# SwiGLU up-projection's seven-product scheme with weight sums built by accumulating DMAs, separate weight pools, and a paired start of the down-projection

A Trainium2 kernel in Tile, reviewed for correctness before it was run.

## The reference

~~~python
import math
import jax, jax.numpy as jnp
from jax import lax
import numpy as np
D_MODEL = 1024
BATCH = 1
SEQ = 512
DEPTH = 2
N_A = DEPTH // 2
N_B = DEPTH - N_A
MIX_W = D_MODEL
MEM_W = D_MODEL
IN_W = MIX_W + MEM_W
POOL_WINDOWS = (2, 4, 8, 16)
N_POOL = len(POOL_WINDOWS)
POOL_C = MIX_W // N_POOL
DIFF_HEADS = 4
DIFF_HD = 128
DIFF_VD = 2 * DIFF_HD
Q_BLOCK = 128
SUBLN_EPS = 1e-5
ROPE_THETA = 500000.0
ROT_DIM = DIFF_HD // 4
N_MEM = 256
MEM_HEADS = 4
MEM_HD = MEM_W // MEM_HEADS
D_FF = ((8 * D_MODEL // 3 + 255) // 256) * 256
NORM_EPS = 1e-6
kernel_name = "yoco_pool_diffattn_memory_block"
def rmsnorm(x, g, eps=NORM_EPS):
    xf = x.astype(jnp.float32)
    y = xf * lax.rsqrt(jnp.mean(xf * xf, axis=-1, keepdims=True) + eps)
    return (y * g.astype(jnp.float32)).astype(x.dtype)
def rope_tables(seq_len):
    pos = jnp.arange(seq_len, dtype=jnp.float32)
    inv_freq = jnp.power(jnp.float32(ROPE_THETA), -jnp.arange(0, ROT_DIM, 2, dtype=jnp.float32) / ROT_DIM)
    ang = pos[:, None] * inv_freq[None, :]
    ang = jnp.concatenate([ang, ang], axis=-1)
    return jnp.cos(ang), jnp.sin(ang)
def apply_partial_rope(t, cos, sin):
    shp = (1, t.shape[1]) + (1,) * (t.ndim - 3) + (ROT_DIM,)
    c = cos.reshape(shp)
    s = sin.reshape(shp)
    tr = t[..., :ROT_DIM].astype(jnp.float32)
    half = ROT_DIM // 2
    rot = jnp.concatenate([-tr[..., half:], tr[..., :half]], axis=-1)
    return jnp.concatenate([(tr * c + rot * s).astype(t.dtype), t[..., ROT_DIM:]], axis=-1)
def multi_scale_pool(u, w_pool, scale):
    b, s, _ = u.shape
    uf = u.astype(jnp.float32).reshape(b, s, N_POOL, POOL_C)
    csum = lax.cumsum(uf, axis=1)
    t = jnp.arange(s)
    outs = []
    for g, w in enumerate(POOL_WINDOWS):
        cg = csum[:, :, g]
        lagged = jnp.pad(cg, ((0, 0), (w, 0), (0, 0)))[:, :s]
        cnt = jnp.minimum(t + 1, w).astype(jnp.float32)[None, :, None]
        outs.append((cg - lagged) / cnt - uf[:, :, g])
    pooled = jnp.stack(outs, axis=2).astype(u.dtype)
    y = jnp.einsum('bsgc,gce->bsge', pooled, w_pool).reshape(b, s, MIX_W)
    return y * scale
def shared_kv(h, g_kv, w_kv, cos, sin):
    b, s, _ = h.shape
    kv = rmsnorm(h, g_kv) @ w_kv
    k = kv[..., :DIFF_HEADS * 2 * DIFF_HD].reshape(b, s, DIFF_HEADS, 2, DIFF_HD)
    v = kv[..., DIFF_HEADS * 2 * DIFF_HD:].reshape(b, s, DIFF_HEADS, DIFF_VD)
    return apply_partial_rope(k, cos, sin), v
def diff_attention(zq, k, v, lq1, lk1, lq2, lk2, g_sub, lambda_init, cos, sin):
    b, s, _ = zq.shape
    q = apply_partial_rope(zq.reshape(b, s, DIFF_HEADS, 2, DIFF_HD), cos, sin)
    lam = (jnp.exp(jnp.sum(lq1.astype(jnp.float32) * lk1.astype(jnp.float32)))
           - jnp.exp(jnp.sum(lq2.astype(jnp.float32) * lk2.astype(jnp.float32)))
           + lambda_init)
    scale = DIFF_HD ** -0.5
    nblk = s // Q_BLOCK
    qb = q.reshape(b, nblk, Q_BLOCK, DIFF_HEADS, 2, DIFF_HD).transpose(1, 0, 2, 3, 4, 5)
    kpos = jnp.arange(s)
    def one_block(args):
        qi, bi = args
        qpos = bi * Q_BLOCK + jnp.arange(Q_BLOCK)
        sc = jnp.einsum('bqhcd,bkhcd->bhcqk', qi, k).astype(jnp.float32) * scale
        mask = kpos[None, :] <= qpos[:, None]
        sc = jnp.where(mask[None, None, None], sc, -jnp.inf)
        p = jax.nn.softmax(sc, axis=-1)
        a = p[:, :, 0] - lam * p[:, :, 1]
        return jnp.einsum('bhqk,bkhe->bqhe', a.astype(v.dtype), v)
    o = lax.map(one_block, (qb, jnp.arange(nblk)))
    o = o.transpose(1, 0, 2, 3, 4).reshape(b, s, DIFF_HEADS, DIFF_VD)
    o = rmsnorm(o, g_sub, SUBLN_EPS) * (1.0 - lambda_init)
    return o.reshape(b, s, MIX_W)
def memory_attention(zq, mem, g_mem, w_mem_kv):
    b, s, _ = zq.shape
    q = zq.reshape(b, s, MEM_HEADS, MEM_HD)
    kv = rmsnorm(mem, g_mem) @ w_mem_kv
    m = mem.shape[1]
    km = kv[..., :MEM_W].reshape(b, m, MEM_HEADS, MEM_HD)
    vm = kv[..., MEM_W:].reshape(b, m, MEM_HEADS, MEM_HD)
    sc = jnp.einsum('bshd,bmhd->bhsm', q, km).astype(jnp.float32) * (MEM_HD ** -0.5)
    p = jax.nn.softmax(sc, axis=-1)
    o = jnp.einsum('bhsm,bmhd->bshd', p.astype(vm.dtype), vm)
    return o.reshape(b, s, MEM_W)
def swiglu(x, w_gate, w_up, w_down):
    return (jax.nn.silu(x @ w_gate) * (x @ w_up)) @ w_down
def setup_inputs(seed: int = 0) -> dict:
    key = jax.random.key(seed)
    ks = jax.random.split(key, 24)
    f32 = jnp.float32
    def nrm(k, shape, fan_in):
        return jax.random.normal(k, shape, f32) * (fan_in ** -0.5)
    def gain(k, shape):
        return 1.0 + 0.02 * jax.random.normal(k, shape, f32)
    return {
        "x": jax.random.normal(ks[0], (BATCH, SEQ, D_MODEL), f32),
        "mem": jax.random.normal(ks[1], (BATCH, N_MEM, D_MODEL), f32),
        "w_in": nrm(ks[2], (DEPTH, D_MODEL, IN_W), D_MODEL),
        "w_out": nrm(ks[3], (DEPTH, IN_W, D_MODEL), IN_W),
        "g_mix": gain(ks[4], (DEPTH, D_MODEL)),
        "g_ffn": gain(ks[5], (DEPTH, D_MODEL)),
        "w_gate": nrm(ks[6], (DEPTH, D_MODEL, D_FF), D_MODEL),
        "w_up": nrm(ks[7], (DEPTH, D_MODEL, D_FF), D_MODEL),
        "w_down": nrm(ks[8], (DEPTH, D_FF, D_MODEL), D_FF),
        "g_mem": gain(ks[9], (DEPTH, D_MODEL)),
        "w_mem_kv": nrm(ks[10], (DEPTH, D_MODEL, 2 * MEM_W), D_MODEL),
        "pool_w": nrm(ks[11], (N_A, N_POOL, POOL_C, POOL_C), POOL_C),
        "pool_scale": 1.0 + 0.1 * jax.random.normal(ks[12], (N_A, MIX_W), f32),
        "g_kv": gain(ks[13], (D_MODEL,)),
        "w_kv": nrm(ks[14], (D_MODEL, DIFF_HEADS * 2 * DIFF_HD + DIFF_HEADS * DIFF_VD), D_MODEL),
        "lam_q1": 0.1 * jax.random.normal(ks[15], (N_B, DIFF_HD), f32),
        "lam_k1": 0.1 * jax.random.normal(ks[16], (N_B, DIFF_HD), f32),
        "lam_q2": 0.1 * jax.random.normal(ks[17], (N_B, DIFF_HD), f32),
        "lam_k2": 0.1 * jax.random.normal(ks[18], (N_B, DIFF_HD), f32),
        "g_subln": gain(ks[19], (N_B, DIFF_VD)),
        "g_final": gain(ks[20], (D_MODEL,)),
    }
def reference(x, mem, w_in, w_out, g_mix, g_ffn, w_gate, w_up, w_down, g_mem, w_mem_kv,
              pool_w, pool_scale, g_kv, w_kv, lam_q1, lam_k1, lam_q2, lam_k2, g_subln, g_final):
    cos, sin = rope_tables(x.shape[1])
    h = x
    k_sh = None
    v_sh = None
    for i in range(DEPTH):
        z = rmsnorm(h, g_mix[i]) @ w_in[i]
        z_mix = z[..., :MIX_W]
        z_memq = z[..., MIX_W:]
        if i < N_A:
            mix = multi_scale_pool(z_mix, pool_w[i], pool_scale[i])
        else:
            j = i - N_A
            lambda_init = 0.8 - 0.6 * math.exp(-0.3 * i)
            mix = diff_attention(z_mix, k_sh, v_sh, lam_q1[j], lam_k1[j], lam_q2[j], lam_k2[j],
                                 g_subln[j], lambda_init, cos, sin)
        mem_out = memory_attention(z_memq, mem, g_mem[i], w_mem_kv[i])
        h = h + jnp.concatenate([mix, mem_out], axis=-1) @ w_out[i]
        h = h + swiglu(rmsnorm(h, g_ffn[i]), w_gate[i], w_up[i], w_down[i])
        if i == N_A - 1:
            k_sh, v_sh = shared_kv(h, g_kv, w_kv, cos, sin)
    return rmsnorm(h, g_final)
_drawn_inputs = setup_inputs
def setup_inputs(seed=0):
    import zlib
    import numpy as np
    out = dict(_drawn_inputs(seed))
    spreads = {}
    factors = {'g_mix': 3.506,
     'g_ffn': 2.816,
     'g_mem': 8.0,
     'g_kv': 4.97,
     'g_subln': 8.0,
     'g_final': 2.945}
    for name, (base, spread) in spreads.items():
        noise = np.random.default_rng([zlib.crc32(name.encode()), seed]).standard_normal(out[name].shape)
        drawn = base * np.exp(spread * noise) if base else spread * noise
        out[name] = __import__('jax').numpy.asarray(drawn.astype(out[name].dtype))
    for name, factor in factors.items():
        out[name] = (out[name] * factor).astype(out[name].dtype)
    return out
~~~

## The kernel before

This version passed the check below.

Parts that the change does not touch are left out, as marked.

~~~python
import math
from contextlib import ExitStack
import concourse.bass as bass
import concourse.tile as tile
from concourse import mybir
from concourse._compat import with_exitstack
F32 = mybir.dt.float32
F32R = mybir.dt.float32r
BF16 = mybir.dt.bfloat16
I32 = mybir.dt.int32
AF = mybir.ActivationFunctionType
ALU = mybir.AluOpType
AX = mybir.AxisListType
P = 128
D = 1024
S = 512
NM = 256
DFF = 2816
KD = D // P
KF = DFF // P
NT = S // P
HEADS = 4
HD = 128
WINDOWS = (2, 4, 8, 16)
NORM_EPS = 1e-6
SUBLN_EPS = 1e-5
LAMBDA_INIT = 0.8 - 0.6 * math.exp(-0.3 * 1)
G_MIX, G_FFN, G_MEM, G_KV, G_FINAL, G_POOL, G_SUB = 0, 16, 32, 48, 56, 64, 72
N_GAIN = 74
N_SLOT = 41
N_TMP = 9
AHEAD = 2
AHEAD7 = 2
EARLY7 = 2
R_H = 2.5
R_SM = 6.6
R_T = 1.98
R_DP = 4.4
R_DS = 3.84
R_N = 3.78
R_X = 1.4
R_ROPE = 8.68
R_M = 5.5
R_F = 1.6
R_Q = 6.0
R_K = 1.2
R_0 = 27.5
R_A = 4.5
R_B = 3.0
R_N1 = 1.0
OUT = ((0, 1), (2, 3), (4, 5), (6,), (7,))
R_C = 4.5
SECOND = "Q0 k0 q0 k1 v0 q1* v1 Q1 k2 q2* Q2 k3 Q3 q3* v2 v3 K0 h0 h1 h2 V0 h3 h4 K1 V1 h5 K2 V2 K3 a0 a1 a2 V3 a3 h6 h7 b0 b1 b2 b3"
WARM = (256, 256, 256, 256)
FIRST = "q0 q1 k0 i0 i2 i1 o0 k1* v0 o1 v1 i3 o2 k2 q2* o3 k3 v2 q3* v3"
PARTS = 2
START = "x0 p0 x1 x2 x3 p1 x4 x5 s0 r0 x6 x7 s1 w3 r1 s2 s3 r2 r3 s4 s5 s6 s7"
class Pace:
    def __init__(self):
        self.now, self.due = 0.0, {}
    def at(self, event, delay=0.0):
        self.due[event] = self.now + delay
    def when(self, ready):
        return ready if isinstance(ready, float) else self.due.get(ready, math.inf)
    def run(self, tasks):
        tasks = [[t, self.now] for t in tasks]
        while tasks:
            task = next((t for t in tasks if self.when(t[1]) <= self.now), None)
            if task is None:
                self.now = min(self.when(t[1]) for t in tasks)
                assert self.now < math.inf
                continue
            task[1] = self.now
            step = next(task[0], None)
            if step is None:
                tasks.remove(task)
            elif step[0] == "pe":
                self.now += step[1]
                task[1] = self.now
            elif step[0] == "rest":
                task[1] = self.now + step[1]
            elif step[0] == "need":
                task[1] = step[1]
            else:
                tasks.insert(0, [step[1], self.now])
@with_exitstack
def trunk(ctx, tc, xT, memT, w_in, w_out, w_out1, w_gate, w_up, w_down, w_mk, w_mv, pool_w, w_k, w_v,
          gains, lams, c_ident, c_mask, c_rope, c_cnt, out):
    nc = tc.nc
    V, A = nc.vector, nc.scalar
    pace = Pace()
    first_loads = [True]
    const = ctx.enter_context(tc.tile_pool(name="const", bufs=1))
    res = ctx.enter_context(tc.tile_pool(name="res", bufs=1))
    slots = ctx.enter_context(tc.tile_pool(name="slots", bufs=N_SLOT))
    tmp = ctx.enter_context(tc.tile_pool(name="tmp", bufs=N_TMP))
    sml = ctx.enter_context(tc.tile_pool(name="sml", bufs=8))
    ps_mm = ctx.enter_context(tc.tile_pool(name="ps_mm", bufs=4, space=bass.MemoryType.PSUM))
    ps_sc = ctx.enter_context(tc.tile_pool(name="ps_sc", bufs=2, space=bass.MemoryType.PSUM))
    ps_tr = ctx.enter_context(tc.tile_pool(name="ps_tr", bufs=2, space=bass.MemoryType.PSUM))
    def slot(name, shape=(2, S), dtype=F32R, parts=P):
        return slots.tile([parts, *shape], dtype, tag="s", name=name)
    def duo(name):
        t = slot(name)
        return t[:, 0, :], t[:, 1, :]
    def tt(name="t"):
        return tmp.tile([P, S], F32, tag="t", name=name)
    def mmps(name="mm"):
        return ps_mm.tile([P, S], F32, tag="mm", name=name)
    def trps(name="tr"):
        return ps_tr.tile([P, S], F32, tag="tr", name=name)
    def small(n, name):
        return sml.tile([P, n], F32, tag=f"s{n}", name=name)
    f = lambda ap: ap.bitcast(F32)
    def mm(ps, l, r, start, stop, **more):
        tc.keep_in_program_order(nc.tensor.matmul(ps, lhsT=l, rhs=r, start=start, stop=stop, **more))
    def tr(out, in_):
        tc.keep_in_program_order(nc.tensor.transpose(out=out, in_=in_, identity=ident))
    def group(ps, terms, first=True, last=True, **more):
        n = len(terms)
        for i, (l, r) in enumerate(terms):
            mm(ps, l, r, first and i == 0, last and i == n - 1, **more)
            if i % 6 == 5 or i == n - 1:
                yield "pe", (i % 6 + 1) * r.shape[-1] / 2370
    def three(whi, wlo, xhi, xlo):
        return [(whi, xhi), (whi, xlo), (wlo, xhi)]
    def queued(ins):
        if first_loads[0]:
            tc.keep_in_program_order(ins)
    def split(src, hi, lo, scale=None):
        if scale is None:
            queued(A.copy(out=hi, in_=src))
            queued(V.tensor_tensor(out=lo, in0=src, in1=f(hi), op=ALU.subtract))
        else:
            queued(A.activation(out=hi, in_=src, func=AF.Copy, scale=scale))
            queued(V.scalar_tensor_tensor(out=lo, in0=src, scalar=scale, in1=f(hi), op0=ALU.mult, op1=ALU.subtract))
    class Load:
        early = 0
        def __init__(self, src, kt, cols):
            self.src, self.kt, self.cols = src, kt, cols
        def tiles(self):
            self.raw = slot("raw", (self.kt, self.cols), F32)
            self.hi, self.lo = slot("whi", (self.kt, self.cols)), slot("wlo", (self.kt, self.cols))
        def part(self, ks):
            raw, hi, lo = [t[:, ks, :] for t in (self.raw, self.hi, self.lo)]
            nc.sync.dma_start(out=raw, in_=self.src[:, ks, :])
            split(raw, hi, lo)
        def fetch(self):
            pass
        def parts(self):
            self.tiles()
            self.part(slice(0, self.kt))
            return self.hi, self.lo
    plan, loaded, used, fetched = [], [], [0], [0]
    def load_to(n):
        while len(loaded) < min(n, len(plan)):
            i = len(loaded)
            while fetched[0] < len(plan) and fetched[0] <= i + plan[fetched[0]].early:
                plan[fetched[0]].fetch()
                fetched[0] += 1
            loaded.append(plan[i].parts())
    def weights():
        used[0] += 1
        load_to(used[0] + (AHEAD if isinstance(plan[min(used[0], len(plan) - 1)], Load) else AHEAD7))
        return loaded[used[0] - 1]
    def unit(loads, go, need=None):
        plan.extend(x if hasattr(x, "parts") else Load(*x) for x in loads)
        return go, need
    def stream(units):
        for go, need in units:
            if need is not None:
                yield "need", need
            yield from go()
    g_sb = const.tile([P, N_GAIN], F32, name="g_sb")
    nc.scalar.dma_start(out=g_sb, in_=gains)
    def gain(base, k):
        return g_sb[:, base + k:base + k + 1]
    h = [res.tile([P, S], F32, tag=f"h{k}", name=f"h{k}") for k in range(KD)]
    ident = const.tile([P, P], F32, name="ident")
    ident_b = const.tile([P, P], BF16, name="ident_b")
    ones_d = const.tile([P, 2], F32, name="ones_d")
    V.memset(ones_d, 1.0 / D)
    A.copy(out=small(2, "warm"), in_=ones_d)
    idle = tt("idle")
    V.memset(idle, 0.0)
    for n in WARM:
        mm(trps("warm")[:, :n], idle[:, :P], idle[:, :n], True, True)
    class Sums:
        def __init__(self, n=S):
            self.n, self.first, self.acc = n, None, None
        def add(self, t):
            sq = tt("sq")[:, :self.n]
# ... lines 193 to 195 left out
            elif self.acc is None:
                self.acc = tt("acc")[:, :self.n]
                queued(V.tensor_tensor(out=self.acc, in0=self.first, in1=sq, op=ALU.add))
            else:
                queued(V.tensor_tensor(out=self.acc, in0=self.acc, in1=sq, op=ALU.add))
    def columns(acc, n, width, eps, name, more=None):
# ... lines 202 to 205 left out
        y = sml.tile([P, n], F32, tag=f"r{n}", name=name)
        V.tensor_reduce(out=v, in_=ps[:, :n * P].rearrange("p (n t) -> p n t", n=n), axis=AX.X, op=ALU.add)
        if more is None:
            V.tensor_scalar(out=v, in0=v, scalar1=1.0 / width, scalar2=eps, op0=ALU.mult, op1=ALU.add)
        else:
            V.scalar_tensor_tensor(out=v, in0=v, scalar=1.0 / width, in1=more, op0=ALU.mult, op1=ALU.add)
        V.tensor_scalar(out=y.bitcast(I32), in0=v.bitcast(I32), scalar1=-0.5, scalar2=float(0x5F3759DF),
                        op0=ALU.mult, op1=ALU.add)
        for _ in range(3):
            V.tensor_tensor(out=t, in0=v, in1=y, op=ALU.mult)
            V.scalar_tensor_tensor(out=t, in0=t, scalar=-0.5, in1=y, op0=ALU.mult, op1=ALU.mult)
            V.scalar_tensor_tensor(out=y, in0=t, scalar=1.5, in1=y, op0=ALU.add, op1=ALU.mult)
        return y
    def rows(cols, n):
        ps = trps("ps_row")
        for i in range(n):
            tr(ps[:, i * P:(i + 1) * P], cols[:, i:i + 1].broadcast_to([P, P]))
        return ps[:, :n * P]
    def norm_rows(sums, n, rest, event, dst, cols=None):
        yield "rest", rest
        y = columns(sums.acc, n, D, NORM_EPS, "rc")
        if cols is not None:
            V.tensor_copy(out=cols, in_=y)
        yield "pe", 0.4
        yield "rest", R_C
        A.copy(out=dst, in_=rows(y, n))
        pace.at(event, 1.0)
        yield "pe", 0.4
    def norm_columns(sums, rest, event, dst):
        yield "rest", rest
        V.tensor_copy(out=dst, in_=columns(sums.acc, NT, D, NORM_EPS, "rc"))
        pace.at(event)
        yield "pe", 0.4
    class Norm:
        def __init__(self, base):
            self.base, self.xs, self.sums = base, ([], []), Sums()
        def __call__(self, k):
            x_split(self.base, k, self.xs)
            self.sums.add(h[k])
    class Norm7:
        def __init__(self, base):
            self.base, self.sums = base, Sums()
            self.of = {n: [None] * 4 for n in (1, 2, 3, 4, 5, 6, 7)}
        def __call__(self, k):
            q, of = k % 4, self.of
            g, gq = gain(self.base, k), gain(self.base, q)
            one, two = slice(0, NM), slice(NM, S)
            if k < 4:
                a, b = duo("xa")
                d = tt("xd")[:, one]
                split(h[k][:, one], a[:, one], b[:, one], g)
                V.tensor_tensor(out=d, in0=h[k][:, one], in1=h[k][:, two], op=ALU.subtract)
                split(d, a[:, two], b[:, two], g)
                of[1][q], of[7][q] = (a[:, one], b[:, one]), (a[:, two], b[:, two])
            else:
                a, b = duo("xb")
                split(h[k], a, b, g)
                of[2][q], of[4][q] = (a[:, one], b[:, one]), (a[:, two], b[:, two])
                x, t = tt("xs"), tt("xt")
                A.activation(out=x, in_=h[k], func=AF.Copy, scale=g)
                V.scalar_tensor_tensor(out=t[:, one], in0=h[q][:, two], scalar=gq, in1=x[:, two], op0=ALU.mult, op1=ALU.add)
                V.scalar_tensor_tensor(out=t[:, two], in0=h[q][:, one], scalar=gq, in1=t[:, one], op0=ALU.mult, op1=ALU.subtract)
                a, b = duo("xc")
                split(t, a, b)
                of[5][q], of[6][q] = (a[:, one], b[:, one]), (a[:, two], b[:, two])
                V.tensor_tensor(out=x[:, one], in0=x[:, one], in1=t[:, two], op=ALU.add)
                if q % 2 == 0:
                    self.last = duo("xe")
                a, b = [x_[:, (q % 2) * NM:(q % 2 + 1) * NM] for x_ in self.last]
                split(x[:, one], a, b)
                of[3][q] = a, b
            self.sums.add(h[k])
    def x_split(base, k, xs):
        a, b = duo("x")
        split(h[k], a, b, gain(base, k))
        xs[0].append(a)
        xs[1].append(b)
    def tile_of(src, kt=KD):
        return [(src[:, ks:min(ks + KD, kt), :], min(KD, kt - ks), P) for ks in range(0, kt, KD)]
    def proj(ps, xs, kt=KD):
        for ks in range(0, kt, KD):
            n = min(KD, kt - ks)
            whi, wlo = weights()
            terms = []
            for k in range(n):
                terms += three(whi[:, k, :], wlo[:, k, :], xs[0][ks + k], xs[1][ks + k])
            yield from group(ps, terms, ks == 0, ks + n == kt)
    m_row = const.tile([P, NM], F32, name="m_row")
    m_col = const.tile([P, NM // P], F32, name="m_col")
    mem_x, mem_k, mem_v, mem_q = {}, {}, {}, {}
    mo = {0: [], 1: []}
    def mem_load(j):
        t = tt("memraw")
        nc.sync.dma_start(out=t.rearrange("p (k m) -> p k m", k=2), in_=memT[:, 2 * j:2 * j + 2, :])
        return t
    def mem_split(l, j, raw, ms):
        a, b = duo("m")
        for i in range(2):
            sl = slice(i * NM, (i + 1) * NM)
            split(raw[:, sl], a[:, sl], b[:, sl], gain(G_MEM + 8 * l, 2 * j + i))
            ms[0].append(a[:, sl])
            ms[1].append(b[:, sl])
    def mem_keys(l, n, need=None):
        def go():
            ps = mmps("mk") if l or n else ps_sc.tile([P, S], F32, tag="sc", name="mk")
            for i in range(2):
                yield from proj(ps[:, i * NM:(i + 1) * NM], mem_x[l])
            yield "spawn", leave(ps, *duo("mk"))
        def leave(ps, kh, kl):
            yield "need", "m_row"
            t = tt("mk32")
# ... lines 317 to 321 left out
        return unit(tile_of(w_mk[l, 2 * n]) + tile_of(w_mk[l, 2 * n + 1]), go, need)
    def token_major(src, xs, nt, cols, store, event, after):
        def go():
            w = [weights() for _ in range(2)]
            x, out = xs(), []
            for t2 in range(nt // 2):
# ... lines 328 to 339 left out
                yield "spawn", leave(ps, t2, out)
        def leave(ps, t2, out):
            yield "need", after
            a, b = out[t2]
# ... lines 344 to 353 left out
    def mem_queries(l, n, xs, need=None, at_once=False):
        def go():
            mem_q[l, n] = []
            if at_once:
# ... lines 358 to 372 left out
    def mem_chain(l, scales):
        for n in range(HEADS):
# ... lines 375 to 381 left out
            for pair in range(NT // 2):
                ps = ps_sc.tile([P, 2, NM], F32, tag="sc", name="msc")
# ... lines 384 to 404 left out
            for pair, p in enumerate(probs):
# ... lines 406 to 410 left out
                yield "pe", 0.5
                sl = slice(pair * NM, (pair + 1) * NM)
                split(ps.rearrange("p m j t -> p m (j t)"), th[:, :, sl], tl[:, :, sl])
            yield "rest", R_T
            yield "need", ("mv", l, n)
            (vh, vl), = mem_v[l, n]
            for i in range(2):
                ps = mmps("mo")
                terms = []
                for m in range(2):
                    sl = slice(m * 256 + i * P, m * 256 + (i + 1) * P)
                    terms += three(vh[:, sl], vl[:, sl], th[:, m, :], tl[:, m, :])
                yield from group(ps, terms)
                a, b = duo("mo")
                split(ps, a, b)
                mo[l].append((a, b))
            pace.at(("mo", l, n), 2.0)
    def out_tile(src, j, tiles, need=None, after=None):
        def go():
            t = tiles()
            ps = mmps("wo")
            yield from proj(ps, ([a for a, _ in t], [b for _, b in t]))
            V.tensor_tensor(out=h[j], in0=ps, in1=h[j], op=ALU.add)
            if after is not None:
                after(j)
        return unit(tile_of(src[j]), go, need)
    def out_pair(src, jj, tiles, need=None, after=None):
        def go():
            t = tiles()
            whi, wlo = weights()
            for i in range(2):
                j = 2 * jj + i
                ps = mmps("wo")
                sl = slice(i * P, (i + 1) * P)
                terms = []
                for k in range(4):
                    terms += three(whi[:, k, sl], wlo[:, k, sl], *t[k])
                yield from group(ps, terms)
                V.tensor_tensor(out=h[j], in0=ps, in1=h[j], op=ALU.add)
                if after is not None:
                    after(j)
        return unit([(src[jj], 4, 256)], go, need)
    class Pieces:
        early = EARLY7
        def __init__(self, l, j, n, product, i, block):
            self.l, self.j, self.n, self.product, self.i, self.block = l, j, n, product, i, block
        def get(self, name):
            w, kt = {"B11": (w_gate, 0), "B21": (w_gate, 4), "B12": (w_up, 0), "B22": (w_up, 4)}[name]
            kt += 2 * self.i
            t = slot("raw", (self.n, 2, P), F32)
            nc.sync.dma_start(out=t, in_=w[self.l, self.j:self.j + self.n, :, kt:kt + 2, :].rearrange("j p k c -> p j k c"))
            self.block[name, self.i] = t
        def fetch(self):
            for name in {1: ("B11",), 2: ("B21",), 6: ("B12", "B22")}.get(self.product, ()):
                self.get(name)
        def parts(self):
            b = lambda name: self.block[name, self.i]
            tensor = lambda out, in0, in1, op: V.tensor_tensor(out=out, in0=in0, in1=in1, op=op)
            if self.product == 6:
                tensor(b("B11"), b("B12"), b("B11"), ALU.subtract)
                self.block["T2", self.i] = slot("raw", (self.n, 2, P), F32)
                tensor(b("T2"), b("B11"), b("B22"), ALU.subtract)
            elif self.product == 7:
                tensor(b("B12"), b("B22"), b("B12"), ALU.subtract)
            elif self.product == 4:
                tensor(b("B21"), b("B21"), b("T2"), ALU.add)
            raw = b({1: "B11", 2: "B21", 6: "T2", 5: "B11", 7: "B12", 4: "B21", 3: "B22"}[self.product])
            hi, lo = slot("whi", (2, self.n, P)), slot("wlo", (2, self.n, P))
            split(raw.rearrange("p j k c -> p k j c"), hi, lo)
            return [t.rearrange("p k j c -> p k (j c)") for t in (hi, lo)]
    def ffn_up(l, norm, rc, hid):
        def one(u):
            j, n = 4 * u, min(4, KF - 4 * u)
            w = n * P
            for i in range(0, n, 2):
                hid.append(slot("hid", (2, S), F32))
            mine, done, block = hid[2 * u:], [0], {}
            def product(p, pss, start=False):
                more = {} if start else {"skip_group_check": True}
                for i in range(2):
                    whi, wlo = weights()
                    for t in range(2):
                        tk = slice(t * P, (t + 1) * P)
                        terms = []
                        for k in range(2):
                            xh, xl = norm.of[p][2 * i + k]
                            terms += [(xh[:, tk], whi[:, k, :]), (xl[:, tk], whi[:, k, :]), (xh[:, tk], wlo[:, k, :])]
                        yield from group(pss[t][:, :w], terms, start and i == 0, i == 1, **more)
            def go():
                r, z = [mmps("ffr") for _ in range(2)], [ps_sc.tile([P, S], F32, tag="sc", name="ffz") for _ in range(2)]
                c11, c12, c22 = [[tt(name)[:, :w] for _ in range(2)] for name in ("c11", "c12", "c22")]
                yield from product(1, r, True)
                for t in range(2):
                    A.copy(out=c11[t], in_=r[t][:, :w])
                yield from product(2, z, True)
                for t in range(2):
                    V.tensor_tensor(out=c11[t], in0=z[t][:, :w], in1=c11[t], op=ALU.add)
                    yield "spawn", silu(c11[t], c11[t], t)
                yield from product(6, r)
                for t in range(2):
                    A.copy(out=c12[t], in_=r[t][:, :w])
                q = [mmps("ffq") for _ in range(2)]
                yield from product(5, q, True)
                yield from product(7, r)
                for t in range(2):
                    A.copy(out=c22[t], in_=r[t][:, :w])
                    V.tensor_tensor(out=c22[t], in0=q[t][:, :w], in1=c22[t], op=ALU.add)
                yield from product(4, r)
                for t in range(2):
                    yield "spawn", leave(tt("c21")[:, :w], r[t][:, :w], c22[t], 2 + t)
                yield from product(3, q)
                for t in range(2):
                    V.tensor_tensor(out=c12[t], in0=q[t][:, :w], in1=c12[t], op=ALU.add)
                    yield "spawn", leave(c11[t], None, c12[t], t)
            def silu(out, in_, t):
                yield "need", ("rc", l)
                A.activation(out=out, in_=in_, func=AF.Silu, scale=rc[:, t:t + 1])
            def leave(g, ps, up, t):
                yield "need", ("rc", l)
                if ps is not None:
                    A.activation(out=g, in_=ps, func=AF.Silu, scale=rc[:, t:t + 1])
                V.scalar_tensor_tensor(out=up, in0=up, scalar=rc[:, t:t + 1], in1=g, op0=ALU.mult, op1=ALU.mult)
                yield "rest", R_H
                ps = trps("htr")
                for i in range(n):
                    tr(ps[:, i * P:(i + 1) * P], up[:, i * P:(i + 1) * P])
                yield "pe", 0.11 * n
                for i, t_ in enumerate(mine):
                    A.copy(out=t_[:, :, t * P:(t + 1) * P], in_=ps[:, 2 * i * P:2 * (i + 1) * P].rearrange("p (a t) -> p a t", a=2))
                done[0] += 1
                if done[0] == 4:
                    pace.at(("hid", l, u))
            return unit([Pieces(l, j, n, p, i, block) for p in (1, 2, 6, 5, 7, 4, 3) for i in range(2)], go)
        return [one(u) for u in range((KF + 3) // 4)]
    def ffn_down(l, hid, parts, after, n_tiles=KD):
        def one(j):
            def go():
                ps = mmps("down")
                for ks in range(0, KF, KD):
                    n = min(KD, KF - ks)
                    if j == 0:
                        yield "need", ("hid", l, (ks + n - 1) // 4)
                        for k in range(ks, ks + n):
                            a, b = duo("hidp")
                            split(hid[k // 2][:, k % 2, :], a, b)
                            parts[0].append(a)
                            parts[1].append(b)
                    whi, wlo = weights()
                    terms = []
                    for k in range(n):
                        terms += three(whi[:, k, :], wlo[:, k, :], parts[0][ks + k], parts[1][ks + k])
                    yield from group(ps, terms, ks == 0, ks + n == KF)
                V.tensor_tensor(out=h[j], in0=ps, in1=h[j], op=ALU.add)
                after(j)
            return unit(tile_of(w_down[l, j], KF), go)
        return [one(j) for j in range(n_tiles)]
    mix0 = {}
    zs = {}
    cnt = const.tile([P, 16], F32, name="cnt")
    def pool_in(g):
        w = WINDOWS[g]
        def go():
            pss = []
            for i in range(2):
                ps = mmps("z")
                yield from proj(ps, norm0.xs)
                pss.append(ps)
            yield "spawn", leave(pss)
        def leave(pss):
            yield "need", "rb0"
            zs[g] = []
            for ps in pss:
                u = tt("u")
                V.tensor_tensor(out=u, in0=ps, in1=rb0, op=ALU.mult)
                s, d = u, 1
                while d < w:
                    n = tt("win")
                    V.tensor_tensor(out=n[:, d:], in0=s[:, d:], in1=s[:, :S - d], op=ALU.add)
                    A.copy(out=n[:, :d], in_=s[:, :d])
                    s, d = n, 2 * d
                o = tt("pooled")
                V.scalar_tensor_tensor(out=o[:, w:], in0=s[:, w:], scalar=1.0 / w, in1=u[:, w:],
                                       op0=ALU.mult, op1=ALU.subtract)
                V.tensor_tensor(out=o[:, :w], in0=s[:, :w], in1=cnt[:, :w], op=ALU.mult)
                V.tensor_tensor(out=o[:, :w], in0=o[:, :w], in1=u[:, :w], op=ALU.subtract)
                a, b = duo("p")
                split(o, a, b)
                zs[g].append((a, b))
            pace.at(("z", g), 5.0)
        return unit(tile_of(w_in[0, 2 * g]) + tile_of(w_in[0, 2 * g + 1]), go)
    def pool_out(g):
        def go():
            whi, wlo = weights()
            mix0[g] = []
            for e in range(2):
                ps = mmps("py")
                sl = slice(e * P, (e + 1) * P)
                terms = []
                for c in range(2):
                    terms += three(whi[:, c, sl], wlo[:, c, sl], *zs[g][c])
                yield from group(ps, terms)
                a, b = duo("mix")
                split(ps, a, b, gain(G_POOL, 2 * g + e))
                mix0[g].append((a, b))
# ... lines 615 to 620 left out
    def roped(srcs, rb=None):
# ... lines 622 to 642 left out
        return out
    def diff_qk(src, n, xs, store, event, rb=None, need=None):
        def go():
            pss = []
            for c in range(2):
# ... lines 648 to 655 left out
    def diff_scores(n, probs, s0):
        yield "need", ("dk", n)
        yield "need", ("dq", n)
        for i in range(NT):
# ... lines 660 to 664 left out
            for c in range(2):
                ps = ps_sc.tile([P, S], F32, tag="sc", name="dsc")
# ... lines 667 to 686 left out
    def diff_chain():
        for n in range(HEADS):
# ... lines 689 to 695 left out
            for i in range(NT):
# ... lines 697 to 702 left out
                for j in range(0, i + 1, 2):
                    n_ = min(2, i + 1 - j)
                    split(ps[:, j:j + n_, :], *[t[j // 2][:, :n_, sl] for t in at])
            yield "rest", R_T
            yield "need", ("dv", n)
            v = diff_v[n,]
            o32, sq = [], []
            for e in range(2):
                ps = mmps("do")
                for j in range(NT):
                    lo_ = min(j * P, 256)
                    vh, vl = v[j // 2]
                    col = slice((j % 2) * 256 + e * P, (j % 2) * 256 + (e + 1) * P)
                    yield from group(ps[:, lo_:], three(vh[:, col], vl[:, col], ah[j][:, lo_:], al[j][:, lo_:]),
                                     j == 0, j == NT - 1)
                o = tt("o32")
                A.copy(out=o, in_=ps)
                s = tt("osq")
                A.activation(out=s, in_=o, func=AF.Square)
                o32.append(o)
                sq.append(s)
            V.tensor_tensor(out=sq[0], in0=sq[0], in1=sq[1], op=ALU.add)
            yield "spawn", sub_norm(n, o32, sq[0], s0)
    def sub_norm(n, o32, acc, s0):
        yield "rest", 3.0
        e0 = small(NT, "e0")
        V.scalar_tensor_tensor(out=e0, in0=s0, scalar=SUBLN_EPS, in1=s0, op0=ALU.mult, op1=ALU.mult)
        y = columns(acc, NT, 2 * HD, None, "rco", more=e0)
        yield "pe", 0.1
        yield "rest", R_N
        ro = rows(y, NT)
        yield "pe", 0.4
        for e in range(2):
            V.scalar_tensor_tensor(out=o32[e], in0=o32[e], scalar=g_sub[:, e:e + 1], in1=ro, op0=ALU.mult, op1=ALU.mult)
            a, b = duo("d")
            split(o32[e], a, b)
            mix1.append((a, b))
        pace.at(("mix", n), 3.0)
    norm0, norm1, xk = Norm(G_MIX), Norm(G_MIX + 8), ([], [])
    norm_f = [Norm7(G_FFN), Norm7(G_FFN + 8)]
    rcf = [const.tile([P, NT], F32, name=f"rcf{l}") for l in range(2)]
    hid = [], []
    hids = [([], []), ([], [])]
    half = [Sums(NM) for _ in range(2)]
    rb0 = slot("rb0", (S,), F32)
    x0, x1 = lambda: norm0.xs, lambda: norm1.xs
    first = []
    kinds = {"q": lambda n, need: mem_queries(0, n, x0, need, not first), "k": lambda n, need: mem_keys(0, n, need),
             "v": lambda n, need: mem_values(0, n), "i": lambda n, need: pool_in(n), "o": lambda n, need: pool_out(n)}
    for step in FIRST.split():
        n = int(step[1])
        first.append(kinds[step[0]](n, ("ms", 0, n - 1) if step[2:] == "*" else "mem" if step == "k0" else None))
    first += [out_tile(w_out[0], j, lambda: [t for g in range(4) for t in mix0[g]]) for j in range(KD)]
    first += [out_tile(w_out[1], j, lambda: mo[0], ("mo", 0, 3), norm_f[0]) for j in range(KD)]
    feed0 = ffn_up(0, norm_f[0], rcf[0], hid[0]) + ffn_down(0, hid[0], hids[0], norm1)
    rc1 = const.tile([P, NT], F32, name="rc1")
    rb1 = slot("rb1", (S,), F32)
    def resplit():
        yield "need", ("dq", 3)
        for k in range(KD):
            x_split(G_KV, k, xk)
            yield "rest", R_X
        pace.at("xk")
    second = []
    kinds = {"q": lambda n, need: mem_queries(1, n, x1, need), "k": lambda n, need: mem_keys(1, n, need),
             "v": lambda n, need: mem_values(1, n), "Q": lambda n, need: diff_qk(w_in[1], n, x1, diff_q, "dq"),
             "K": lambda n, need: diff_qk(w_k, n, lambda: xk, diff_k, "dk", rb1, ("ds", n - 1) if n else "xk"),
             "V": lambda n, need: diff_values(n), "h": lambda n, need: out_tile(w_out[2], n, lambda: mo[1], ("mo", 1, 3)),
             "a": lambda n, need: out_pair(w_out1[0], n, lambda: mix1[:4], ("mix", 1)),
             "b": lambda n, need: out_pair(w_out1[1], n, lambda: mix1[4:], ("mix", 3), norm_f[1])}
    for step in SECOND.split():
        n = int(step[1])
        second.append(kinds[step[0]](n, ("ms", 1, n - 1) if step[2:] == "*" else None))
    eps = const.tile([P, 1], F32, name="eps")
    V.memset(eps, NORM_EPS)
    def after(j):
        for i in range(2):
            hj = h[j][:, i * NM:(i + 1) * NM]
            half[i].add(hj)
            if j < KD - 1:
                A.activation(out=hj, in_=hj, func=AF.Copy, scale=gain(G_FINAL, j))
        if j == 2:
            A.activation(out=small(2, "warm"), in_=half[0].acc[:, :2], func=AF.Sqrt)
    def final(i):
# ... lines 787 to 789 left out
        for t in range(n):
            mm(ps[:, 2 * t:2 * t + 2], half[i].acc[:, t * P:(t + 1) * P], ones_d, True, True)
        yield "pe", 0.1
        y = small(n, "rf")
# ... lines 794 to 797 left out
        sl = slice(i * NM, (i + 1) * NM)
        for g, ks in enumerate(OUT):
            o = tt("out").rearrange("p (k t) -> p k t", k=2)
            for j, k in enumerate(ks):
                if k < KD - 1:
                    V.tensor_tensor(out=o[:, j, :], in0=h[k][:, sl], in1=rf, op=ALU.mult)
                else:
# ... lines 805 to 824 left out
    mask_b = const.tile([P, P], BF16, name="mask_b")
    neg_lam = const.tile([P, 1], F32, name="neg_lam")
    g_sub = const.tile([P, 2], F32, name="g_sub")
    def x_in():
# ... lines 829 to 869 left out
        ls = const.tile([P, 2], F32, name="ls")
# ... lines 871 to 874 left out
    rc0 = const.tile([P, NT], F32, name="rc0")
    pos0, neg0 = const.tile([P, NT], F32, name="pos0"), const.tile([P, NT], F32, name="neg0")
# ... lines 877 to 885 left out
    pos1 = const.tile([P, 2, NT], F32, name="pos1")
    neg1 = const.tile([P, 2, NT], F32, name="neg1")
# ... lines 888 to 910 left out
def _laid_out(i):
    import numpy as np
    a = {k: np.asarray(v) for k, v in i.items()}
    def feature(x):
        return x.T.reshape(-1, P, x.shape[0]).transpose(1, 0, 2)
    def blocks(w, cols=P):
        *lead, k, n = w.shape
        w = w.reshape(*lead, k // P, P, n // cols, cols)
        m = len(lead)
        return w.transpose(*range(m), m + 2, m + 1, m, m + 3)
    def wide(w, kt, cols):
        *lead, k, n = w.shape
        m = len(lead)
# ... lines 924 to 950 left out
def kernel(**inputs):
# ... lines 952 to 956 left out
    for name, v in {**_laid_out(inputs), **_constants()}.items():
        v = _np.ascontiguousarray(v)
        arrays[f"in_{name}"] = v
        args.append(nc.dram_tensor(f"in_{name}", v.shape, mybir.dt.from_np(v.dtype), kind="ExternalInput").ap())
    out = nc.dram_tensor("out_0", (P, KD, S), F32, kind="ExternalOutput").ap()
# ... lines 962 to 967 left out
~~~

## The change

The seven-product multiplication of the gate/up projection is re-signed so that every weight combination is a plain sum. Accumulating DMAs from the GpSimd queue build those sums in place, so VectorE no longer adds or subtracts weight tiles. Streamed weights, apart from product 1's raw tiles, move out of the shared slots into three rotating pools (raw, high, low) of three buffers each. The first two down-projection tiles run interleaved while the hidden tiles are split, and the output tiles finish in an order that lets the normalised operands be formed earlier.

~~~diff
--- before.py
+++ after.py
@@ -26,9 +26,10 @@
 SUBLN_EPS = 1e-5
 LAMBDA_INIT = 0.8 - 0.6 * math.exp(-0.3 * 1)
 G_MIX, G_FFN, G_MEM, G_KV, G_FINAL, G_POOL, G_SUB = 0, 16, 32, 48, 56, 64, 72
 N_GAIN = 74
-N_SLOT = 41
+N_SLOT = 32
+N_W = 3
 N_TMP = 9
 AHEAD = 2
 AHEAD7 = 2
 EARLY7 = 2
@@ -49,9 +50,9 @@
 R_B = 3.0
 R_N1 = 1.0
 OUT = ((0, 1), (2, 3), (4, 5), (6,), (7,))
 R_C = 4.5
-SECOND = "Q0 k0 q0 k1 v0 q1* v1 Q1 k2 q2* Q2 k3 Q3 q3* v2 v3 K0 h0 h1 h2 V0 h3 h4 K1 V1 h5 K2 V2 K3 a0 a1 a2 V3 a3 h6 h7 b0 b1 b2 b3"
+SECOND = "Q0 k0 q0 k1 v0 q1* v1 Q1 k2 q2* Q2 k3 Q3 q3* v2 v3 K0 h0 h1 h2 V0 h3 h4 K1 V1 h5 K2 V2 K3 a0 a1 a2 V3 a3 h6 h7 b0 b2 b1 b3"
 WARM = (256, 256, 256, 256)
 FIRST = "q0 q1 k0 i0 i2 i1 o0 k1* v0 o1 v1 i3 o2 k2 q2* o3 k3 v2 q3* v3"
 PARTS = 2
 START = "x0 p0 x1 x2 x3 p1 x4 x5 s0 r0 x6 x7 s1 w3 r1 s2 s3 r2 r3 s4 s5 s6 s7"
@@ -92,15 +93,20 @@
     first_loads = [True]
     const = ctx.enter_context(tc.tile_pool(name="const", bufs=1))
     res = ctx.enter_context(tc.tile_pool(name="res", bufs=1))
     slots = ctx.enter_context(tc.tile_pool(name="slots", bufs=N_SLOT))
+    wr, wh, wl = [ctx.enter_context(tc.tile_pool(name=n, bufs=N_W)) for n in ("wr", "wh", "wl")]
     tmp = ctx.enter_context(tc.tile_pool(name="tmp", bufs=N_TMP))
     sml = ctx.enter_context(tc.tile_pool(name="sml", bufs=8))
     ps_mm = ctx.enter_context(tc.tile_pool(name="ps_mm", bufs=4, space=bass.MemoryType.PSUM))
     ps_sc = ctx.enter_context(tc.tile_pool(name="ps_sc", bufs=2, space=bass.MemoryType.PSUM))
     ps_tr = ctx.enter_context(tc.tile_pool(name="ps_tr", bufs=2, space=bass.MemoryType.PSUM))
     def slot(name, shape=(2, S), dtype=F32R, parts=P):
         return slots.tile([parts, *shape], dtype, tag="s", name=name)
+    def raw_tile(kt, cols):
+        return wr.tile([P, kt, cols], F32, tag="w", name="raw")
+    def cut_tiles(kt, cols):
+        return [pool.tile([P, kt, cols], F32R, tag="w", name=name) for pool, name in ((wh, "whi"), (wl, "wlo"))]
     def duo(name):
         t = slot(name)
         return t[:, 0, :], t[:, 1, :]
     def tt(name="t"):
@@ -138,10 +144,10 @@
         early = 0
         def __init__(self, src, kt, cols):
             self.src, self.kt, self.cols = src, kt, cols
         def tiles(self):
-            self.raw = slot("raw", (self.kt, self.cols), F32)
-            self.hi, self.lo = slot("whi", (self.kt, self.cols)), slot("wlo", (self.kt, self.cols))
+            self.raw = raw_tile(self.kt, self.cols)
+            self.hi, self.lo = cut_tiles(self.kt, self.cols)
         def part(self, ks):
             raw, hi, lo = [t[:, ks, :] for t in (self.raw, self.hi, self.lo)]
             nc.sync.dma_start(out=raw, in_=self.src[:, ks, :])
             split(raw, hi, lo)
@@ -242,14 +248,14 @@
         def __call__(self, k):
             x_split(self.base, k, self.xs)
             self.sums.add(h[k])
     class Norm7:
-        def __init__(self, base):
-            self.base, self.sums = base, Sums()
+        def __init__(self, base, minus):
+            self.base, self.minus, self.sums = base, minus, Sums()
             self.of = {n: [None] * 4 for n in (1, 2, 3, 4, 5, 6, 7)}
         def __call__(self, k):
             q, of = k % 4, self.of
-            g, gq = gain(self.base, k), gain(self.base, q)
+            g, gq, mq = gain(self.base, k), gain(self.base, q), self.minus[:, q:q + 1]
             one, two = slice(0, NM), slice(NM, S)
             if k < 4:
                 a, b = duo("xa")
                 d = tt("xd")[:, one]
@@ -262,10 +268,10 @@
                 split(h[k], a, b, g)
                 of[2][q], of[4][q] = (a[:, one], b[:, one]), (a[:, two], b[:, two])
                 x, t = tt("xs"), tt("xt")
                 A.activation(out=x, in_=h[k], func=AF.Copy, scale=g)
-                V.scalar_tensor_tensor(out=t[:, one], in0=h[q][:, two], scalar=gq, in1=x[:, two], op0=ALU.mult, op1=ALU.add)
-                V.scalar_tensor_tensor(out=t[:, two], in0=h[q][:, one], scalar=gq, in1=t[:, one], op0=ALU.mult, op1=ALU.subtract)
+                V.scalar_tensor_tensor(out=t[:, one], in0=h[q][:, two], scalar=gq, in1=x[:, two], op0=ALU.mult, op1=ALU.subtract)
+                V.scalar_tensor_tensor(out=t[:, two], in0=h[q][:, one], scalar=mq, in1=t[:, one], op0=ALU.mult, op1=ALU.add)
                 a, b = duo("xc")
                 split(t, a, b)
                 of[5][q], of[6][q] = (a[:, one], b[:, one]), (a[:, two], b[:, two])
                 V.tensor_tensor(out=x[:, one], in0=x[:, one], in1=t[:, two], op=ALU.add)
@@ -451,33 +457,32 @@
                     after(j)
         return unit([(src[jj], 4, 256)], go, need)
     class Pieces:
         early = EARLY7
+        source = {1: "B11", 2: "B21", 5: "B12", 3: "B22", 6: "B22", 7: "B12", 4: "B21"}
         def __init__(self, l, j, n, product, i, block):
             self.l, self.j, self.n, self.product, self.i, self.block = l, j, n, product, i, block
-        def get(self, name):
-            w, kt = {"B11": (w_gate, 0), "B21": (w_gate, 4), "B12": (w_up, 0), "B22": (w_up, 4)}[name]
+        def move(self, product):
+            w, kt = {"B11": (w_gate, 0), "B21": (w_gate, 4), "B12": (w_up, 0), "B22": (w_up, 4)}[self.source[product]]
             kt += 2 * self.i
-            t = slot("raw", (self.n, 2, P), F32)
-            nc.sync.dma_start(out=t, in_=w[self.l, self.j:self.j + self.n, :, kt:kt + 2, :].rearrange("j p k c -> p j k c"))
-            self.block[name, self.i] = t
+            src = w[self.l, self.j:self.j + self.n, :, kt:kt + 2, :].rearrange("j p k c -> p j k c")
+            if product in (1, 2, 3):
+                t = slot("rawa", (self.n, 2, P), F32) if product == 1 else raw_tile(2 * self.n, P).rearrange("p (j k) c -> p j k c", k=2)
+                nc.sync.dma_start(out=t, in_=src)
+                self.block[product, self.i] = t
+            else:
+                t = self.block[{5: 1, 6: 5, 4: 6, 7: 3}[product], self.i]
+                nc.gpsimd.dma_start(out=t, in_=src, accum_op=ALU.add)
+                self.block[product, self.i] = t
         def fetch(self):
-            for name in {1: ("B11",), 2: ("B21",), 6: ("B12", "B22")}.get(self.product, ()):
-                self.get(name)
+            if self.product in (1, 2, 3):
+                self.move(self.product)
         def parts(self):
-            b = lambda name: self.block[name, self.i]
-            tensor = lambda out, in0, in1, op: V.tensor_tensor(out=out, in0=in0, in1=in1, op=op)
-            if self.product == 6:
-                tensor(b("B11"), b("B12"), b("B11"), ALU.subtract)
-                self.block["T2", self.i] = slot("raw", (self.n, 2, P), F32)
-                tensor(b("T2"), b("B11"), b("B22"), ALU.subtract)
-            elif self.product == 7:
-                tensor(b("B12"), b("B22"), b("B12"), ALU.subtract)
-            elif self.product == 4:
-                tensor(b("B21"), b("B21"), b("T2"), ALU.add)
-            raw = b({1: "B11", 2: "B21", 6: "T2", 5: "B11", 7: "B12", 4: "B21", 3: "B22"}[self.product])
-            hi, lo = slot("whi", (2, self.n, P)), slot("wlo", (2, self.n, P))
+            raw = self.block[self.product, self.i]
+            hi, lo = [t.rearrange("p (k j) c -> p k j c", k=2) for t in cut_tiles(2 * self.n, P)]
             split(raw.rearrange("p j k c -> p k j c"), hi, lo)
+            for product in {1: (5,), 5: (6,), 6: (4,), 3: (7,)}.get(self.product, ()):
+                self.move(product)
             return [t.rearrange("p k j c -> p k (j c)") for t in (hi, lo)]
     def ffn_up(l, norm, rc, hid):
         def one(u):
             j, n = 4 * u, min(4, KF - 4 * u)
@@ -497,32 +502,35 @@
                             terms += [(xh[:, tk], whi[:, k, :]), (xl[:, tk], whi[:, k, :]), (xh[:, tk], wlo[:, k, :])]
                         yield from group(pss[t][:, :w], terms, start and i == 0, i == 1, **more)
             def go():
                 r, z = [mmps("ffr") for _ in range(2)], [ps_sc.tile([P, S], F32, tag="sc", name="ffz") for _ in range(2)]
-                c11, c12, c22 = [[tt(name)[:, :w] for _ in range(2)] for name in ("c11", "c12", "c22")]
+                c11, c12, c22 = [[None, None] for _ in range(3)]
                 yield from product(1, r, True)
                 for t in range(2):
+                    c11[t] = tt("c11")[:, :w]
                     A.copy(out=c11[t], in_=r[t][:, :w])
                 yield from product(2, z, True)
                 for t in range(2):
                     V.tensor_tensor(out=c11[t], in0=z[t][:, :w], in1=c11[t], op=ALU.add)
                     yield "spawn", silu(c11[t], c11[t], t)
+                q = [mmps("ffq") for _ in range(2)]
+                yield from product(5, q, True)
+                for t in range(2):
+                    c22[t] = tt("c22")[:, :w]
+                    A.copy(out=c22[t], in_=q[t][:, :w])
+                yield from product(3, q)
                 yield from product(6, r)
                 for t in range(2):
+                    c12[t] = tt("c12")[:, :w]
                     A.copy(out=c12[t], in_=r[t][:, :w])
-                q = [mmps("ffq") for _ in range(2)]
-                yield from product(5, q, True)
+                    V.tensor_tensor(out=c12[t], in0=q[t][:, :w], in1=c12[t], op=ALU.subtract)
+                    yield "spawn", leave(c11[t], None, c12[t], t)
                 yield from product(7, r)
                 for t in range(2):
-                    A.copy(out=c22[t], in_=r[t][:, :w])
-                    V.tensor_tensor(out=c22[t], in0=q[t][:, :w], in1=c22[t], op=ALU.add)
+                    V.tensor_tensor(out=c22[t], in0=c22[t], in1=r[t][:, :w], op=ALU.subtract)
                 yield from product(4, r)
                 for t in range(2):
                     yield "spawn", leave(tt("c21")[:, :w], r[t][:, :w], c22[t], 2 + t)
-                yield from product(3, q)
-                for t in range(2):
-                    V.tensor_tensor(out=c12[t], in0=q[t][:, :w], in1=c12[t], op=ALU.add)
-                    yield "spawn", leave(c11[t], None, c12[t], t)
             def silu(out, in_, t):
                 yield "need", ("rc", l)
                 A.activation(out=out, in_=in_, func=AF.Silu, scale=rc[:, t:t + 1])
             def leave(g, ps, up, t):
@@ -539,32 +547,39 @@
                     A.copy(out=t_[:, :, t * P:(t + 1) * P], in_=ps[:, 2 * i * P:2 * (i + 1) * P].rearrange("p (a t) -> p a t", a=2))
                 done[0] += 1
                 if done[0] == 4:
                     pace.at(("hid", l, u))
-            return unit([Pieces(l, j, n, p, i, block) for p in (1, 2, 6, 5, 7, 4, 3) for i in range(2)], go)
+            return unit([Pieces(l, j, n, p, i, block) for p in (1, 2, 5, 3, 6, 7, 4) for i in range(2)], go)
         return [one(u) for u in range((KF + 3) // 4)]
     def ffn_down(l, hid, parts, after, n_tiles=KD):
+        def put(j, ps):
+            V.tensor_tensor(out=h[j], in0=ps, in1=h[j], op=ALU.add)
+            after(j)
+        def two():
+            pss = [mmps("down") for _ in range(2)]
+            for ks in range(0, KF, KD):
+                n = min(KD, KF - ks)
+                yield "need", ("hid", l, (ks + n - 1) // 4)
+                for k in range(ks, ks + n):
+                    a, b = duo("hidp")
+                    split(hid[k // 2][:, k % 2, :], a, b)
+                    parts[0].append(a)
+                    parts[1].append(b)
+                w = [weights() for _ in pss]
+                for k in range(n):
+                    for ps, (whi, wlo) in zip(pss, w):
+                        yield from group(ps, three(whi[:, k, :], wlo[:, k, :], parts[0][ks + k], parts[1][ks + k]),
+                                         ks + k == 0, ks + k == KF - 1)
+            for j, ps in enumerate(pss):
+                put(j, ps)
         def one(j):
             def go():
                 ps = mmps("down")
-                for ks in range(0, KF, KD):
-                    n = min(KD, KF - ks)
-                    if j == 0:
-                        yield "need", ("hid", l, (ks + n - 1) // 4)
-                        for k in range(ks, ks + n):
-                            a, b = duo("hidp")
-                            split(hid[k // 2][:, k % 2, :], a, b)
-                            parts[0].append(a)
-                            parts[1].append(b)
-                    whi, wlo = weights()
-                    terms = []
-                    for k in range(n):
-                        terms += three(whi[:, k, :], wlo[:, k, :], parts[0][ks + k], parts[1][ks + k])
-                    yield from group(ps, terms, ks == 0, ks + n == KF)
-                V.tensor_tensor(out=h[j], in0=ps, in1=h[j], op=ALU.add)
-                after(j)
+                yield from proj(ps, parts, KF)
+                put(j, ps)
             return unit(tile_of(w_down[l, j], KF), go)
-        return [one(j) for j in range(n_tiles)]
+        both = [x for pair in zip(*(tile_of(w_down[l, j], KF) for j in range(2))) for x in pair]
+        return [unit(both, two)] + [one(j) for j in range(2, n_tiles)]
     mix0 = {}
     zs = {}
     cnt = const.tile([P, 16], F32, name="cnt")
     def pool_in(g):
@@ -738,9 +753,11 @@
             split(o32[e], a, b)
             mix1.append((a, b))
         pace.at(("mix", n), 3.0)
     norm0, norm1, xk = Norm(G_MIX), Norm(G_MIX + 8), ([], [])
-    norm_f = [Norm7(G_FFN), Norm7(G_FFN + 8)]
+    minus = const.tile([P, 2 * KD], F32, name="minus")
+    V.tensor_scalar_mul(minus, g_sb[:, G_FFN:G_FFN + 2 * KD], -1.0)
+    norm_f = [Norm7(G_FFN, minus[:, :KD]), Norm7(G_FFN + 8, minus[:, KD:])]
     rcf = [const.tile([P, NT], F32, name=f"rcf{l}") for l in range(2)]
     hid = [], []
     hids = [([], []), ([], [])]
     half = [Sums(NM) for _ in range(2)]
@@ -752,9 +769,9 @@
     for step in FIRST.split():
         n = int(step[1])
         first.append(kinds[step[0]](n, ("ms", 0, n - 1) if step[2:] == "*" else "mem" if step == "k0" else None))
     first += [out_tile(w_out[0], j, lambda: [t for g in range(4) for t in mix0[g]]) for j in range(KD)]
-    first += [out_tile(w_out[1], j, lambda: mo[0], ("mo", 0, 3), norm_f[0]) for j in range(KD)]
+    first += [out_tile(w_out[1], j, lambda: mo[0], ("mo", 0, 3), norm_f[0]) for j in (0, 4, 1, 5, 2, 6, 3, 7)]
     feed0 = ffn_up(0, norm_f[0], rcf[0], hid[0]) + ffn_down(0, hid[0], hids[0], norm1)
     rc1 = const.tile([P, NT], F32, name="rc1")
     rb1 = slot("rb1", (S,), F32)
     def resplit():
~~~

## The check

The check is the build for the chip, then a run in the instruction-level simulator with its race detector on. The run must end, and the outputs must be finite and agree with the reference within bounds. The ways it can end:

A. it passes
B. a data race: two accesses to the same memory (SBUF, PSUM or DRAM) that nothing orders, a PSUM bank conflict among them
C. a semaphore race: a wait that different increments can meet, or an increment or clear that is not ordered with a wait and can change what the wait sees
D. deadlock or hang: instructions wait on each other for ever, whether the build finds the cycle, the simulator stops, or the run times out
E. NaN or inf turns up in an output or on the way
F. wrong values: finite, but they differ from the reference by more than the check allows
G. a read of memory that was never written or still holds another tile's data, or an access out of bounds
H. the build refuses the kernel: no space, an operand or instruction that the hardware rules do not allow, or a check of the builder such as low-precision accumulation
I. the chip stops the program with an error

## The review, before the run

**Algebra (highest risk).** Let A11 and A21 be features 0–3 of token halves one and two, and A12 and A22 features 4–7.
- `Norm7` now gives `of[5]` = A21−A22, `of[6]` = A21−A22−A11 (through `mq`), `of[3]` = A12+`of[6]` and `of[7]` = A11−A21.
- The DMA chain 1→5→6→4 gives B11, B11+B12, +B22, +B21. The chain 3→7 gives B22, then B22+B12.
- c12 = P5+P3−(P1+P6) expands to A11·B12+A12·B22.
- c22 = P5−(P1+P6+P7) expands to A21·B12+A22·B22.
- The final `r` = P1+P6+P7+P4 expands to A21·B11+A22·B21. c11 = P1+P2 is unchanged.

All four match. `minus` covers gains 16–31, and its two halves go to the two layers.

**Plan order.** Pieces are listed `(1, 2, 5, 3, 6, 7, 4)`, and `go` consumes products in that same order. For the down pair, `both` interleaves j0 and j1 per ks block, as `w = [weights() for _ in pss]` expects.

**Accumulating DMAs.** `nc.gpsimd.dma_start(out=t, in_=src, accum_op=ALU.add)` is issued after `split` of the same tile.
- It waits for the ACT and DVE reads, and those waited for the load. The next split waits for the accumulate. Tile sees every access on one tile.
- Source and destination are fp32, the queue is GpSimd as accumulation requires, and each destination element is named once.
- The initial load writes the whole tile, so nothing unwritten is read.

**PSUM.** `r` and `q` fill the four `ps_mm` banks.
- `product(3, q)` continues q's group without a start, so it adds to P5. The earlier copy to c22 is ordered before it.
- Every subtraction has only one PSUM operand.
- q is released by the c12 subtraction. r is released by the last `leave`.
- In `two()`, each bank gets one start at k=0 and one stop at k=21.

**Silu before leave.** `leave(c11…)` now comes after five products, about 26 µs at 5.2 µs each. `silu` is spawned after two products. If `rc` were late, the front-inserted `leave` would overtake `silu`. `rc` should be due well before that, so the order should hold.

**Weight pools.** `wr`/`wh`/`wl` have three buffers. Normal use is one current entry plus two ahead.
- `two()` and `token_major` hold two entries and load a fourth. That fourth split waits for the first entry's matmuls, which need only the first two entries and activations already emitted. This is a stall, with no cycle.
- For raw tiles, product 3 stays until product 7's split (entries 10 and 11). The next unit's product 2 is fetched from entry 14 on, after those releases are emitted.
- `START` has `w3` before `s2`. If it loads three entries, it exactly fits.

**Activation slots (least trusted).** These fall from 41 shared to 32 dedicated. Total bytes are the same, apart from 64 for `minus`.
- Up-projection: 14 operand tiles, at most 11 hidden and at most 4 `rawa`, which is 29.
- Down-projection: 22 split tiles plus 7 `norm1` tiles before the last j, also 29.
- Layer-1 attention: xk 8, mo 8, rb1 1, rope 1, remaining dq plus mix 6, next dk 2, dv 2 and `at` 4, which is 32. An early next dv makes 34, but the value matmuls that free six slots should be emitted first.
- The old 41 also held six hi/lo tiles plus raws, so the former room for activations was about the same. Part of this code is not shown, so a build-time slot deadlock stays the main alternative.

**Order changes.** In 0,4,1,5,2,6,3,7 and in b0 b2 b1 b3, h[q] is final before k=q+4, and `self.last` is created at an even q before its odd partner. Only the summation order of the squares moves.

**Shapes and space.** Pieces tiles hold 2·4·128 = 1024 elements, the same as a Load, and the k/j rearranges match on both sides. Numerics stay fp32 with a hi/lo split.

Chances: A 0.70, B 0.05, C 0.02, D 0.11, E 0.01, F 0.04, G 0.02, H 0.04, I 0.01.

Forecast: A

## The result

The version passed the check. It also gave the right result on a Trainium2 chip.

## Which parts matter

Each of these was run through the same check:

- the change without its part at lines 455 to 504 (from `def __init__(self, l, j, n, product, i, block):`) of the kernel before: deadlocked ("DeadlockException: Deadlock detected! / Tile whi_4506 (needed by I-4509, InstTensorCopy from kernel.py::138) is waiting for a slot of tag 'w' of pool 'wh' (bufs=3); all of that tag's slots are held by whi_4432, whi_4450, whi_4500. / Tile raw_4669 (needed by I-4672, InstDMACopy from kernel.py::152) is waiting for a slot of tag 'w' of pool 'wr' (bufs=3); all of that tag's slots are held by raw_4505, raw_4591, raw_4597.")

## Why

**Algebra.** The kernel now forms these operands, with A11 and A21 for features 0–3 of token halves one and two, and A12 and A22 for features 4–7:
- `of[5]` is A21−A22.
- `of[6]` is A21−A22−A11, built through `scalar=mq` with `op1=ALU.add`.
- `of[7]` is A11−A21.
- `of[3]` is A12 plus `of[6]`.

With weight sums B11+B12 (product 5), +B22 (6), +B21 (4) and B22+B12 (7), three expressions result. `c12` = P5+P3−P1−P6 = A11·B12+A12·B22. `c22` = P5−(P1+P6+P7) = A21·B12+A22·B22. The last `r` = P1+P6+P7+P4 = A21·B11+A22·B21. With `gq` left in place of `mq`, or one subtraction reversed, these would not cancel and the values would be wrong (not run).

**Accumulating DMAs.** `nc.gpsimd.dma_start(out=t, in_=src, accum_op=ALU.add)` writes the tile whose previous product was just split. `parts` calls `split(...)` first and `self.move(product)` afterwards. Tile therefore orders split, accumulate and next split on the same tile. Moving before the split would put the next sum into the current product (not run). The map `{5: 1, 6: 5, 4: 6, 7: 3}` relies on plan order `(1, 2, 5, 3, 6, 7, 4)`, in which each key is filled before it is looked up.

**PSUM.** `r` and `q` hold the four `ps_mm` banks. `product(3, q)` has no start, so it adds to P5 after the ACT copy into `c22`. `product(7, r)` adds to P1+P6 after the copy into `c12`. Each VectorE operation in `go` takes at most one PSUM operand.

**Silu before `leave`.** `silu` is spawned after two products and the `c11` `leave` after five, both on `("rc", l)`. Were that event late, the newer task would be placed first. The passing run shows that the values came out right.

**Weight pools.** `two()` takes two entries per block, and each pair loads two more, so the fourth `whi` of a three-buffer pool waits for the first entry's matmuls. In the passing build that is only a stall.

**The run with lines 455–504 put back.** The old `Pieces` draws raw, high and low tiles from `slots`, which has 32 buffers here instead of 41. The build deadlocks.

The waiter `whi_4506` comes after its holders `whi_4432`, `whi_4450` and `whi_4500` in number. `raw_4669` likewise follows `raw_4505`, `raw_4591` and `raw_4597`. If tiles and instructions share one counter, a `Load` takes six numbers: raw, `whi`, `wlo`, DMA, copy, subtract. Both gaps of three in the message (`whi_4506` to I-4509, `raw_4669` to I-4672) agree.

After the load at 4597, numbers 4603–4668 are 66. That is 48 matmuls plus six splits at three numbers each, which matches the second block's matmuls in `two()` and the splits of the third block's 22−16 = 6 tiles. The loads at 4499 and 4505 are adjacent, as are those at 4591 and 4597, which matches one `weights()` pair each. On this count `whi_4506` is the fourth down-projection entry, and `raw_4669` the seventh.

**What stays open.** `whi_4506` needs the first block's matmuls to release `whi_4432` or `whi_4450`. Those matmuls come later in code than its split but do not depend on it. The message names no blocker for them and no waiter in `slots`. So the run shows that the new `Pieces` is needed for the rest of the change to build, but not through which wait. Nor does it separate the accumulating DMAs from the move of tiles out of `slots`, or either from the old loader's meeting with the new plan order `(1, 2, 5, 3, 6, 7, 4)`, which lies outside the lines put back. No other part was left out on its own, and the values of that variant were never reached.

## On a chip

The check ran with the race detector on and reported no unordered access. The point to watch on a chip is whether each accumulate finds its tile at rest: the Trainium skill's "DMA: Bandwidth & Descriptors" says that an accumulate reads its destination and writes it later, and that a write by another accumulate or a plain DMA landing in between is lost. The code relies on Tile's waits there. The version also gave the right result on a Trainium2 chip, so nothing shown points to a difference.

## The review in hindsight

The forecast was right. The deciding steps were the term-by-term expansion of the seven products and the check that "`nc.gpsimd.dma_start(out=t, in_=src, accum_op=ALU.add)` is issued after `split` of the same tile". The review's sentence on the fourth weight entry in `two()`, "This is a stall, with no cycle", matches the passing build.

The extra run adds a caution, though it faults no step of the review, which judged the whole change. The review called the activation slots least trusted and kept them apart from the weight pools. The run with the old `Pieces` deadlocked with `wh` and `wr` as the only pools named, at the point in `two()` that the review had called a stall for the whole change. On the count above, `whi_4432` and `whi_4450` were still held, so the first block's matmuls had not all been scheduled; the message does not show why. The review's condition, "activations already emitted", therefore depends on waits outside the weight pools too. The passing build agrees with it for this version.

The review also counted 29 slots for the up-projection with the new `Pieces`. It noted that the old 41 also held six hi/lo tiles plus raws, and had no need to count the old loader against 32. That count is 14 operands, up to 10 raw tiles, six high/low tiles and the growing hidden tiles. The sum passes 32, which by itself proves only waits, but it suggests that the new loader and the smaller `N_SLOT` belong together.

## What to carry to other kernels

When one change both shrinks a shared pool and moves users out of it, count the users that stay against the new size, and do not assume that the smaller size works without the move: here the change without its new loader deadlocked at build, while the whole passed. A deadlock message lists tiles that wait and their holders, so ask also why each holder's last reader cannot run, since that blocker may not be listed. For sums built in place by accumulating DMAs, check that each one waits for the last read of the tile's previous content and for the completion of every earlier write to the tile, and that the plan order fills every tile before it is extended.
